# A change to a kernel

A Trainium2 kernel in Tile. Each change is traced through the code before it is run; then its result is given, and at the end why.

## The inputs

From the reference program:

~~~python
D_MODEL = 1024
BATCH = 1
SEQ = 1024
DEPTH = 1
N_HEADS = 8
N_KV_HEADS = 2
HEAD_DIM = 64
WINDOW = 128
BLOCK = 128
ATTN_Q = N_HEADS * HEAD_DIM
ATTN_KV = N_KV_HEADS * HEAD_DIM
N_BUCKETS = 32
MAX_EXACT = N_BUCKETS // 2
MAX_DISTANCE = 128
GM_WIDTH = 512
GM_GROUPS = 4
GM_GROUP_DIM = GM_WIDTH // GM_GROUPS
GM_CHUNK = 128
IN_WIDTH = ATTN_Q + 2 * ATTN_KV + 2 * GM_WIDTH + 2 * D_MODEL
N_GROUPS = 4
EXPERTS_PER_GROUP = 8
N_EXPERTS = N_GROUPS * EXPERTS_PER_GROUP
TOP_K = 2
D_EXPERT = 512
MOE_BLOCK = 128
EPS = 1e-6
NEG = -1e30
N_HEADS_DIL = 8
N_HEADS_SB = 8
D_DIL = N_HEADS_DIL * HEAD_DIM
D_SB = N_HEADS_SB * HEAD_DIM
D_MIX = D_DIL + D_SB
DILATION_PATTERNS = ((128, 1), (512, 4), (2048, 16))
SB_BLOCK = 128
N_EXPERTS_2 = N_GROUPS * EXPERTS_PER_GROUP
D_FF_EXPERT = D_MODEL // 2
NORM_EPS = 1e-6
_drawn_inputs = setup_inputs
def setup_inputs(seed=0):
    out = dict(first_inputs(seed))
    for name, value in second_inputs(seed + 1).items():
        if name != "x":
            out[name + "_2"] = value
    return out
def setup_inputs(seed=0):
    import zlib
    import numpy as np
    out = dict(_drawn_inputs(seed))
    spreads = {}
    factors = {'sinks': 8.0,
     'gm_ln_g': 3.454,
     'gm_ln_b': 3.833,
     'gm_b_s': 2.715,
     'b_router_g': 3.923,
     'b_router_e': 3.278,
     'g_mix_2': 6.825,
     'g_dil_out_2': 8.0,
     'g_sb_out_2': 8.0,
     'g_ffn_2': 4.573,
     'g_final_2': 2.868}
    for name, (base, spread) in spreads.items():
        noise = np.random.default_rng([zlib.crc32(name.encode()), seed]).standard_normal(out[name].shape)
        drawn = base * np.exp(spread * noise) if base else spread * noise
        out[name] = jnp.asarray(drawn.astype(out[name].dtype))
    for name, factor in factors.items():
        out[name] = (out[name] * factor).astype(out[name].dtype)
    return out
~~~

## The kernel

This version passes the check below. Parts that the changes do not touch are left out, as marked.

~~~python
from contextlib import ExitStack
from itertools import chain
import concourse.bass as bass
import concourse.tile as tile
from concourse import mybir
from concourse.masks import make_identity
FT = mybir.dt.float32
FR = mybir.dt.float32r
HF = mybir.dt.float16
I32 = mybir.dt.int32
AF = mybir.ActivationFunctionType
OP = mybir.AluOpType
AX = mybir.AxisListType
PSUM = bass.MemoryType.PSUM
P = 128
T = 1024
D = 1024
NB = T // P
KD = D // P
NE = 32
FE = 512
EPS = 1e-6
NEG = -1e30
U = 32
PRE, NPRE = 15, 3
CAPS = {1: (8, 7, 7, 5, 5, 4) + (3,) * 5 + (2,) * 10 + (1,) * 8 + (1, 2, 2),
        2: (7, 6, 5, 4) + (3,) * 6 + (2,) * 14 + (1,) * 5 + (1, 2, 2)}
NQ = max(-(-sum(c) // 4) for c in CAPS.values())
# ... lines 29 to 34 stand in the diff
def rev(ap):
    step, n = ap.ap[-1]
    return bass.AP(tensor=ap.tensor, offset=ap.offset + step * (n - 1), ap=[list(ap.ap[0]), [-step, n]])
FILL = {0: (1, 3, 5, 7), 1: (1, 3, 5, 7), 2: (1, 3, 5), 3: (1, 3, 5)}
class Shared:
    def __init__(self, kern, own, tags):
        self.kern, self.own, self.tags = kern, own, {t: [2 * i, 2 * i + 1] for i, t in enumerate(tags)}
    def tile(self, shape, dt, tag=None, name=None, bufs=1):
        if tag not in self.tags:
            return self.own.tile(shape, dt, tag=tag or name, name=name, bufs=bufs)
        at = self.tags[tag]
        at.reverse()
        return self.kern.held(at[1], shape, dt, name)
class Kern:
# ... lines 49 to 64 left out
    def pool(self, name, bufs=1, psum=False, side=None):
        kw = {"space": PSUM} if psum else {}
        return self.tc.tile_pool(name=name, bufs=bufs, side=side, reuse_waits="tile", **kw)
    def held(self, i, shape, dt, name):
        return self.keep.tile(shape, dt, tag=f"k{i}", name=name, bufs=1)
    def later(self, op, first, why, sync=True):
        kind = mybir.DependencyClass.Sync if sync else mybir.DependencyClass.NoSync
        self.tc.add_manual_dep(op.ins, first.ins.name, mybir.DependencyInfo(kind, mybir.DependencyReason.DATA),
                               reason=why)
    def split(self, pool, src, shape, tag, bufs=None, eng=None):
        nc = self.nc
        kw = {} if bufs is None else {"bufs": bufs}
        hi = pool.tile(shape, FR, tag=tag + "h", name=tag + "h", **kw)
        lo = pool.tile(shape, FR, tag=tag + "l", name=tag + "l", **kw)
        nc.scalar.activation(hi, src, AF.Copy)
        (eng or nc.vector).tensor_sub(lo, src, hi.bitcast(FT))
        return hi, lo
# ... lines 82 to 84 left out
        nc.tensor.matmul(ps, lh, rl, start=False, stop=False)
        nc.tensor.matmul(ps, ll, rh, start=False, stop=last)
        return o
    def rstd(self, pool, ms, tag, bufs=None):
        kw = {} if bufs is None else {"bufs": bufs}
        r = pool.tile(list(ms.shape), FT, tag=tag, name=tag, **kw)
        self.nc.gpsimd.tensor_scalar(r, ms, EPS, None, op0=OP.add)
        self.root = self.nc.gpsimd.tensor_tensor(r, r, self.mhalf[:, :ms.shape[1]], op=OP.pow)
# ... lines 93 to 97 left out
    def ada_first(self, which, p, pp, n):
        nc = self.nc
        ws = [self.ada_tile(which, p, n, 0, *divmod(m, 4)) for m in range(n)]
# ... lines 101 to 103 left out
        yield
        ps = pp.tile([P, 512], FT, tag="mm", name="mm", bufs=2)
        for h in range(4):
            for i in range(4):
                w = ws.pop(0) if ws else self.ada_tile(which, p, n, 0, h, i)
# ... lines 109 to 112 left out
        for c in range(4):
            s = slice(c * P, (c + 1) * P)
            (nc.vector.tensor_copy if c % 2 else nc.scalar.copy)(self.row0[:, s], ps[:, s])
        yield self.mod_cols0(which, pp, "mm", 2)
    def ada_rows(self, which, p, pp, rounds):
# ... lines 118 to 123 left out
        for r in rounds:
            accs = []
            for i in range(4):
                acc = p.tile([P, 512], FT, name="acc", bufs=4)
                for h in range(4):
                    wt = p.tile([P, 2, 512], FT, name="wa", bufs=3)
                    nc.sync.dma_start(wt, w[4 * r + i, :, 2 * h:2 * h + 2, :])
                    for k in range(2):
# ... lines 132 to 134 left out
                        else:
                            nc.vector.scalar_tensor_tensor(acc, wt[:, k], c, acc, op0=OP.mult, op1=OP.add)
                accs.append(acc)
                yield
# ... lines 139 to 142 left out
            yield
    def mod_store(self, which, p, r, ps):
        nc = self.nc
        if r == 0:
            for i in range(4):
                o = slice(32 * i, 32 * i + 1)
# ... lines 149 to 154 left out
        for i in range(4):
            n, o = 4 * r + i, slice(32 * i, 32 * i + 1)
            nc.gpsimd.dma_start(b[o], self.a[f"brow{which}"][n:n + 1, :])
            nc.vector.tensor_add(row[o], ps[o], b[o])
            if n in (8, 9):
                nc.gpsimd.dma_start(g[o], self.a[f"gffn{which}"][n - 8:n - 7, :])
                nc.vector.scalar_tensor_tensor(row[o], row[o], 1.0, g[o], op0=OP.add, op1=OP.mult)
# ... lines 162 to 164 left out
        ps = pp.tile([P, 512], FT, tag=tag, name="mfps", bufs=bufs)
# ... lines 166 to 169 left out
    def mod_first(self, which, sums):
# ... lines 171 to 177 left out
        nc.vector.scalar_tensor_tensor(ab[:, 0, :], ab[:, 0, :], 1.0, bg[:, 2], op0=OP.add, op1=OP.mult)
# ... lines 179 to 220 left out
        ps = pp.tile([P, 512], FT, tag=tag, name="mcps")
# ... lines 222 to 225 left out
    def mod_row(self, pool, which, j, name, after=None, t=None):
        t = pool.tile([P, D], FT, name=name) if t is None else t
        mod = self.scr(f"mod{which}", [12, 512])
        o = self.row = self.nc.sync.dma_start(t, bcast(mod[2 * j:2 * j + 2, :].rearrange("a b -> (a b)")))
        if after is not None:
            self.later(o, after, "blocks first")
        return t
    def gemm(self, pp, w, x, evac, halves=(0, 1), after=None):
        for half in halves:
            s = slice(half * 512, half * 512 + 512)
            ps = pp.tile([P, 512], FT, tag="mm", name="mm", bufs=2)
            for k in range(KD):
                o = self.mm3(ps, w[0][:, k, :], w[1][:, k, :], x[0][:, k, s], x[1][:, k, s], k == 0, k == KD - 1)
                if k == 0 and after is not None:
                    self.later(o, after, "evenly among the scores", False)
            evac(half, ps)
    def granule(self, pool, src, bufs=2, after=None, eng=None):
        raw = pool.tile([P, KD, P], FT, tag="graw", name="graw", bufs=2)
        self.load = self.nc.sync.dma_start(raw, src)
        if after is not None:
            self.later(self.load, after, "urgent loads first", False)
        return self.split(pool, raw, [P, KD, P], "g", bufs, eng if after is None else self.nc.gpsimd)
    def put_q(self, qs, half, ps):
        nc = self.nc
        s = slice(half * 512, half * 512 + 512)
        for h in range(2):
            a, o = slice(64 * h, 64 * h + 64), slice(64 - 64 * h, 128 - 64 * h)
            nc.scalar.activation(qs[h][a, s], ps[a], AF.Copy, scale=0.125)
            nc.vector.scalar_tensor_tensor(qs[h][o, s], ps[a], 0.125, qs[h][a, s].bitcast(FT),
                                           op0=OP.mult, op1=OP.subtract)
    def put_k(self, kh, kl, half, ps, after=None):
        nc = self.nc
        s = slice(half * 512, half * 512 + 512)
        for h in range(2):
            a, o = slice(64 * h, 64 * h + 64), slice(64 - 64 * h, 128 - 64 * h)
            nc.scalar.activation(kh[h][a, s], ps[a], AF.Copy)
            nc.vector.tensor_sub(kl[h][a, s], ps[a], kh[h][a, s].bitcast(FT))
            for t in (kh, kl):
                copy = nc.gpsimd.tensor_copy(t[h][o, s], t[h][a, s])
                if after is not None:
                    self.later(copy, after, "norm first", False)
    def put_v(self, pool, pp, vt, half, ps):
        nc = self.nc
        v = pool.tile([P, 512], FT, name="vT", bufs=1)
        nc.scalar.activation(v, ps, AF.Copy)
        pt = pp.tile([P, 4, P], FT, tag="tp", name="tp", bufs=2)
# ... lines 272 to 290 stand in the diff
        with self.pool("t5f") as p, self.pool("t5fps", 1, psum=True) as pp:
            n = 93
            pos = p.tile([n, 2, 11], I32, name="pos")
            for j in range(2):
                nc.sync.dma_start(pos[:, j], a["positions"][0, j:j + T - 1].rearrange("(p f) -> p f", p=n))
            ahead()
            df = p.tile([n, 11], I32, name="df")
            nc.gpsimd.tensor_tensor(df, pos[:, 1], pos[:, 0], op=OP.subtract)
            ne = p.tile([n, 11], FT, name="ne")
# ... lines 300 to 302 left out
            ps = pp.tile([P, 512], FT, name="ps")
# ... lines 304 to 326 left out
    def t5_tables(self, rows, after):
# ... lines 328 to 330 left out
        for h, row in enumerate(rows):
            self.later(nc.sync.dma_start(flat[h], row), after, "urgent loads first")
# ... lines 333 to 336 left out
    def t5_general(self, tall):
        nc, tc, a = self.nc, self.tc, self.a
        with self.pool("tg") as p:
# ... lines 340 to 342 left out
            for n in range(NB):
# ... lines 344 to 350 left out
                nc.gpsimd.tensor_tensor(d, q.to_broadcast([P, 256]), k, op=OP.subtract)
# ... lines 352 to 369 left out
                nc.gpsimd.affine_select(acc, acc, pattern=[[0, 8], [-1, 256]], base=128, channel_multiplier=1,
                                        compare_op=OP.is_ge, fill=NEG)
                nc.gpsimd.affine_select(acc, acc, pattern=[[0, 8], [1, 256]], base=-1, channel_multiplier=-1,
                                        compare_op=OP.is_ge, fill=NEG)
                for c in range(4):
                    nc.gpsimd.dma_start(tall[1 + n, c], acc[:, c::4, :])
    def dense1(self):
        nc, tc, a = self.nc, self.tc, self.a
        self.cs = {}
        st = {n: ExitStack() for n in ("h", "v", "u", "w", "g", "ya", "yb", "wo")}
        hp = st["h"].enter_context(self.pool("hT1", side="right"))
        wp = Shared(self, st["w"].enter_context(self.pool("w1")), ("graw", "gh", "gl"))
        gp = st["g"].enter_context(self.pool("g1ps", 2, psum=True))
        hh = hp.tile([P, KD, T], FR, name="hh")
        hl = hp.tile([P, KD, T], FR, name="hl")
        tall = self.scr("t5all", [9, 4, P, 2, 256])
        with self.pool("ld") as lp:
            xs = {}
            first = self.ada_first(1, lp, gp, 8)
            def load(b):
                xs[b] = lp.tile([P, D], FT, name="x", bufs=4)
                nc.sync.dma_start(xs[b], a["x"][b * P:(b + 1) * P, :])
# ... lines 392 to 398 left out
            with self.pool("ln1") as p, self.pool("ln1ps", 1, psum=True) as pp:
                rows = [p.tile([P, 384], FT, name=f"row{h}") for h in range(8)]
                xT = p.tile([P, KD, T], FT, name="xT")
                self.t5_rows(p, gp, *self.t5, rows)
                for b in range(4):
                    self.norm_raw(p, pp, xs[b], b, xT)
                for b in range(4, NB):
                    load(b)
                for b in range(4, NB):
                    self.norm_raw(p, pp, xs[b], b, xT)
                ab = next(first)
                for half in range(2):
                    self.modulate(p, xT, ab, hh, hl, half)
                ws = [self.granule(wp, a["w_in1"][8]), self.granule(wp, a["w_in1"][9], after=self.last)]
# ... lines 413 to 415 left out
        ya = [yap.tile([P, 4, T], FR, name=f"ya{j}") for j in range(2)]
# ... lines 417 to 419 left out
        self.sliding(wp, gp, up, ws, hh, hl, ya, flag, tall, v)
        ybp = st["yb"].enter_context(self.pool("yb"))
        yb = [ybp.tile([P, 4, T], FR, name=f"yb{j}") for j in range(2)]
        self.gating(wp, gp, up, hh, hl, v, yb)
        st["u"].close()
        st["v"].close()
        mT = self.scr("mergedT", [KD, P, T])
        with self.pool("mg") as p, self.pool("mgps", 1, psum=True) as pp:
# ... lines 428 to 432 left out
            def gates(j):
                for i in range(2):
                    t = sg[i, j] = p.tile([P, T], FT, name="sg", bufs=4)
                    w = self.granule(wp, a["w_in1"][14 + 8 * i + j])
                    def evac(half, ps, t=t):
                        nc.scalar.activation(t[:, half * 512:half * 512 + 512], ps, AF.Sigmoid)
                    self.gemm(gp, w, (hh, hl), evac)
                    step()
            def weights(j):
                raw = wp.tile([P, KD, P], FT, tag="graw", name="graw", bufs=2)
                nc.sync.dma_start(raw, a["w_ab"][j].rearrange("p i k n -> p (i k) n"))
                pw[j] = self.split(wp, raw, [P, KD, P], "g", 2)
            def merge(j, half, last=False):
                s = slice(half * 512, half * 512 + 512)
                m = p.tile([P, 512], FT, name="m", bufs=2)
                for i, yy in enumerate((ya, yb)):
                    po = gp.tile([P, 512], FT, tag="mm", name="mm", bufs=2)
# ... lines 450 to 481 left out
            g1 = self.mod_row(p, 1, 2, "g1", t=p.tile([P, 2, 512], FT, name="wa", bufs=3).rearrange("p k n -> p (k n)"))
            for b in (2, 3):
                t = slice(b * P, (b + 1) * P)
                raw = p.tile([P, 4, P], FT, tag="acc", name="mraw", bufs=4)
                nc.sync.dma_start(raw, mT[0:4, :, t].rearrange("k p t -> p k t"))
                xt = done[b] = self.held(b - 2, [P, D], FT, "xn")
                nc.sync.dma_start(xt, a["x"][t, :])
                m = [p.tile([P, 4, P], FR, tag="acc", name=f"m{n}", bufs=4) for n in "hl"]
                y = [p.tile([P, 512], FT, tag="m", name="y", bufs=2) for i in range(2)]
                ps = [gp.tile([P, 512], FT, tag="mm", name="mm", bufs=2) for i in range(2)]
                self.block(m, y, ps, raw, wo[0], g1, None, xt, xt, nc.gpsimd.tensor_add)
# ... lines 493 to 496 left out
    def out_weights(self):
        t = self.exU.tile([P, 2, 4, D], FR, tag="gu", name="wo", bufs=2)
        return t[:, 0], t[:, 1]
    def load_out(self, raw, wo, w, k, scale=None):
# ... lines 501 to 503 left out
        hi, lo = wo[0][:, k, :], wo[1][:, k, :]
        nc.scalar.activation(hi, raw, AF.Copy, scale=1.0 if scale is None else scale)
        if scale is not None:
            nc.vector.scalar_tensor_tensor(lo, raw, scale, hi.bitcast(FT), op0=OP.mult, op1=OP.subtract)
        else:
            (nc.gpsimd if k % 3 == 1 else nc.vector).tensor_sub(lo, raw, hi.bitcast(FT))
    def sliding(self, wp, gp, up, ws, hh, hl, ya, flag, tall, v):
        nc, tc, a = self.nc, self.tc, self.a
        with self.pool("sl") as p, self.pool("slps", 2, psum=True) as pp:
# ... lines 513 to 515 left out
            kh = [p.tile([P, T], FR, name=f"kh{j}") for j in range(2)]
            kl = [p.tile([P, T], FR, name=f"kl{j}") for j in range(2)]
            vt = p.tile([P, NB, P], FT, name="vt")
            head = self.last
            puts = (lambda half, ps: self.put_k(kh, kl, half, ps), lambda half, ps: self.put_v(p, pp, vt, half, ps))
            for halves in ((0,), (1,)):
                for w, put in zip(ws, puts):
                    self.gemm(gp, w, (hh, hl), put, halves)
            def queries(c):
                q = qs[c] = [p.tile([P, T], FR, name=f"qs{j}", bufs=2) for j in range(2)]
                w = self.granule(wp, a["w_in1"][10 + c], after=None if c else head)
                for half in range(2):
                    yield lambda after: self.gemm(gp, w, (hh, hl), lambda h, ps: self.put_q(q, h, ps), (half,), after)
            def gates(n):
                w = self.granule(wp, a["w_in1"][n])
                def evac(half, ps):
                    g = up.tile([P, 512], FT, tag="u", name="gv", bufs=4)
                    nc.scalar.activation(g, ps, AF.Copy)
# ... lines 534 to 537 left out
                for half in range(2):
                    yield lambda after: self.gemm(gp, w, (hh, hl), evac, (half,), after)
            qs = {}
# ... lines 541 to 545 left out
            for c in range(4):
                for n in range(NB):
                    bt = p.tile([P, 2, 256], FT, name="bt", bufs=2)
                    nc.sync.dma_start(bt, tall[bass.ds(flag * (n + 1), 1), c].rearrange("o p j k -> p (o j) k"))
                    k0, k1 = max(0, (n - 1) * P), (n + 1) * P
                    nk, b0 = k1 - k0, 256 - (k1 - k0)
                    ps = pp.tile([P, 2, 256], FT, tag="sc", name="sc", bufs=3)
                    s = p.tile([P, 2, 256], FT, name="s", bufs=4)
                    st = p.tile([P, 6, 2], FT, name="st", bufs=3)
                    for j in range(2):
                        q = qs[c][j][:, n * P:(n + 1) * P]
                        nc.tensor.matmul(ps[:, j, :nk], q, kh[j][:, k0:k1], start=True, stop=False)
                        o = nc.tensor.matmul(ps[:, j, :nk], q, kl[j][:, k0:k1], start=False, stop=True)
                        nc.vector.tensor_tensor_reduce(s[:, j, :nk], ps[:, j, :nk], bt[:, j, b0:], 1.0, NEG,
                                                       OP.add, OP.max, st[:, 0, j:j + 1])
# ... lines 561 to 577 left out
                    nc.scalar.activation(pT[:, :, :m], pt[:, :, :m], AF.Copy)
# ... lines 579 to 591 left out
    def gating(self, wp, gp, p, hh, hl, v, yb):
        nc, tc, a = self.nc, self.tc, self.a
        with self.pool("gtps", 2, psum=True) as pp:
# ... lines 595 to 601 left out
            ws = p.tile([P, 4, P], FT, name="ws")
# ... lines 603 to 612 left out
                st = p.tile([P, 6], FT, name="st", bufs=2)
# ... lines 614 to 642 left out
        for half, (y, ps) in enumerate(zip(ys, pss)):
# ... lines 644 to 651 left out
    def out_proj(self, which, mT, wo, x, rs, done=()):
# ... lines 653 to 661 left out
        xs = self.xs = dict(done)
        with self.pool("oin") as pi, self.pool("o") as p, self.pool("ops", 2, psum=True) as pp:
# ... lines 664 to 676 left out
                m = [pi.tile([P, 4, P], FR, name=f"m{n}", bufs=2) for n in "hl"]
# ... lines 678 to 680 left out
            if which == 1:
                raws = {}
                for b in range(NB):
# ... lines 684 to 688 left out
                    if b == 0:
                        g1 = self.mod_row(p, which, 2, "g1")
# ... lines 691 to 699 left out
            else:
# ... lines 701 to 706 left out
                g1 = self.mod_row(p, which, 2, "g1")
# ... lines 708 to 743 left out
    def load_expert(self, which, e, n, d=None):
# ... lines 745 to 750 left out
        cuts = 2 if n == NE - 1 else 1
# ... lines 752 to 758 left out
    def moe(self, which, first):
        nc, tc = self.nc, self.tc
        V = nc.vector
# ... lines 762 to 764 left out
        puts = []
        pp = self.exps
# ... lines 767 to 775 left out
                ps = pp.tile([P, 2, P], FT, name="ps", bufs=3)
# ... lines 777 to 786 left out
                py = pp.tile([P, 2 * P], FT, name="py", bufs=3)
# ... lines 788 to 842 left out
    def router_setup(self, p, pp, which, after, tmp, more):
# ... lines 844 to 860 left out
        rt["A"] = self.mod_row(p, which, 4, "rA", after)
        B = self.mod_row(p, which, 3, "rB0", after, tmp)
        rt["B"] = p.tile([P, D], FT, name="rB")
# ... lines 864 to 872 left out
        rt["hp"] = self.scr(f"hp{which}", [T, D])
        rt["xT"] = p.tile([P, KD, P], FT, name="rxT")
        return rt
    def router_block(self, p, pp, rt, b, xn, h):
# ... lines 877 to 879 left out
        for i in range(2):
            s = slice(512 * i, 512 * i + 512)
            sq = pp.tile([P, 512], FT, tag="sq", name="sq", bufs=1)
            nc.scalar.activation(sq, xn[:, s], AF.Square, scale=1.0 / 32, accum_out=ms[:, i:i + 1])
# ... lines 884 to 887 left out
        nc.gpsimd.tensor_scalar(rs, ms[:, 0:1], ms[:, 1:2], EPS, op0=OP.add, op1=OP.add)
        nc.gpsimd.tensor_tensor(rs, rs, self.mhalf[:, 0:1], op=OP.pow)
        xT = rt["xT"]
        for g in range(2):
# ... lines 892 to 897 left out
            else:
                nc.scalar.activation(xT[:, 4 * g:4 * g + 4, :], ps, AF.Copy)
# ... lines 900 to 902 left out
        nc.vector.scalar_tensor_tensor(rt["L"][:, b, :], pl[:, :36], rs, rt["bias"], op0=OP.mult, op1=OP.add)
        if last:
            nc.scalar.activation(h, h, AF.Copy, scale=rs)
            nc.gpsimd.tensor_add(h, h, rt["B"])
        else:
            nc.vector.scalar_tensor_tensor(h, h, rs, rt["B"], op0=OP.mult, op1=OP.add)
        rt["put"] = nc.sync.dma_start(rt["hp"][b * P:(b + 1) * P, :], h)
        for lo, hi in ((0, NB - 3), (NB - 3, NB)):
            if b == hi - 1:
                self.picks(p, rt, lo, hi)
    def picks(self, p, rt, lo, hi):
        V = self.nc.vector
        n = hi - lo
        L, down = rt["L"][:, lo:hi], self.rk["down"]
        f = lambda shape, name: p.tile(shape, FT, name=f"q{lo}_" + name)
# ... lines 918 to 926 left out
        d = rt["d"][:, lo:hi]
# ... lines 928 to 932 left out
        V.tensor_reduce(sel, pr.rearrange("p b g i -> p b i g"), axis=AX.X, op=OP.add)
        V.tensor_reduce(mx, sel, axis=AX.X, op=OP.max)
        V.tensor_sub(sel, sel, B3(mx, 8))
        o1 = first(sel, 8, "a")
        V.scalar_tensor_tensor(sel, o1, NEG, sel, op0=OP.mult, op1=OP.add)
        m2 = rt["m2"][:, lo:hi]
        V.tensor_reduce(m2, sel, axis=AX.X, op=OP.max)
        V.tensor_sub(sel, sel, B3(m2, 8))
        o2 = first(sel, 8, "b")
        M = rt["M"][:, :, lo:hi]
        for k, o in enumerate((o1, o2)):
# ... lines 944 to 949 left out
    def route_in(self, p, pp, rt):
        nc, cp, which = self.nc, self.cp, rt["which"]
        V = nc.vector
# ... lines 953 to 957 left out
        pc = pp.tile([P, 2 * P], FT, tag="py", name="pc", bufs=3)
        for b in range(NB):
            nc.tensor.matmul(pc[:, :NE], one, M[:, 2, b, :], start=(b == 0), stop=(b == NB - 1))
        pre = pp.tile([P, NB, NE], FT, tag="py", name="pre", bufs=3)
# ... lines 962 to 971 left out
        V.tensor_tensor(l0, mine, cap, op=OP.is_ge)
        V.tensor_add(s0, mine, base)
        V.scalar_tensor_tensor(s0, l0, float(FAR), s0, op0=OP.mult, op1=OP.add)
        V.tensor_mul(own, M[:, 0:2, :, PRE:PRE + NPRE], s0.unsqueeze(1).to_broadcast([P, 2, NB, NPRE]))
        sl = f([P, 2 * NB], "sl0")
        V.tensor_reduce(sl, own.rearrange("p k b e -> p (k b) e"), axis=AX.X, op=OP.add)
# ... lines 978 to 982 left out
        V.scalar_tensor_tensor(cr, pc[:NE, :NE], float(NE), er, op0=OP.mult, op1=OP.add)
        V.tensor_copy(cr[:, PRE:PRE + NPRE], kp)
        V.tensor_tensor_reduce(tm, cr, i32, 1.0, 0.0, OP.mult, OP.add, kc[:, 0:1])
        V.tensor_scalar(tm, cr, kc[:, 0:1], None, op0=OP.is_gt)
        V.tensor_reduce(kc[:, 1:2], tm, axis=AX.X, op=OP.add)
        V.tensor_scalar(X, it[:NE, :NE], kc[:, 1:2], None, op0=OP.is_equal)
        dg = f([NE, 2, NE], "dg")
        for j in range(2):
            V.tensor_tensor_reduce(tm, X, rc[:, j, :], 1.0, 0.0, OP.mult, OP.add, kc[:, 2 + j:3 + j])
            V.tensor_scalar(dg[:, j, :], i32, kc[:, 2 + j:3 + j], None, op0=OP.mult)
        pb = pp.tile([P, 3, NE], FT, tag="py", name="pb", bufs=3)
# ... lines 994 to 1001 left out
        V.tensor_tensor(late, pre, ex_(1), op=OP.is_ge)
        V.tensor_add(S, pre, ex_(0))
        V.scalar_tensor_tensor(S, late, float(FAR), S, op0=OP.mult, op1=OP.add)
# ... lines 1005 to 1007 left out
        V.tensor_reduce(sl, S2.rearrange("p k b e -> p (k b) e"), axis=AX.X, op=OP.add)
# ... lines 1009 to 1014 left out
        V.tensor_reduce(pg, ex, axis=AX.X, op=OP.add)
# ... lines 1016 to 1019 left out
        V.tensor_scalar(w2, e2, 1.0, None, op0=OP.add)
# ... lines 1021 to 1023 left out
        spill = V.tensor_tensor_reduce(tm, pc[:NE, :NE], i32, 1.0, 0.0, OP.mult, OP.add, kc[:, 4:5])
        self.later(spill, table, "slots first", False)
        V.tensor_sub(kc[:, 4:5], kc[:, 4:5], kc[:, 3:4])
        V.tensor_scalar(kc[:, 4:5], kc[:, 4:5], 0.0, float(P - 1), op0=OP.max, op1=OP.add)
        ki = f([NE, 1], "ki", I32)
        V.tensor_copy(ki, kc[:, 4:5])
        V.tensor_single_scalar(ki, ki, 7, op=OP.arith_shift_right)
# ... lines 1031 to 1043 left out
        V.tensor_scalar(kc[:, 5:6], kc[:, 5:6], float(P), kc[:, 3:4], op0=OP.mult, op1=OP.subtract)
# ... lines 1045 to 1048 left out
        V.scalar_tensor_tensor(S, S, float(FAR), late, op0=OP.subtract, op1=OP.mult)
        V.tensor_mul(S2, M2, S.unsqueeze(1).to_broadcast([P, 2, NB, NE]))
        over = cp.tile([P, 2 * NB], FT, name="over")
        V.tensor_reduce(over, S2.rearrange("p k b e -> p (k b) e"), axis=AX.X, op=OP.add)
        V.tensor_scalar(over, over, float(FAR), None, op0=OP.add)
        self.rt = {"spill": (spill, o), "g0": g0, "s0": s0, "gx": gx, "sx": sx, "order": order, "more": more, "over": over, "wts": wts, "hp": rt["hp"]}
    def slot_table(self, p, pp, sl, n, gx, sx, add=0.0):
        nc = self.nc
        V = nc.vector
# ... lines 1058 to 1060 left out
        V.tensor_scalar(si[:, 0], sl, add, None, op0=OP.add)
# ... lines 1062 to 1070 left out
        for g in range(2):
            m = slice(NB * g, NB * g + NB)
# ... lines 1073 to 1078 left out
        V.scalar_tensor_tensor(t1, pt[:, :n], -1.0, t1, op0=OP.add, op1=OP.add)
        V.tensor_scalar(t2, pt[:, :n], float(T), -float(T), op0=OP.is_gt, op1=OP.mult)
        V.tensor_add(gx, t1, t2)
        return V.tensor_copy(sx, t1)
    def combine(self, p, pp, which, b, xt):
        nc = self.nc
        wts = self.rt["wts"]
        y = self.scr(f"y{which}", [2 * T, D])
        for k in range(2):
            ys = p.tile([P, D], FT, name="cy", bufs=6)
            self.yload = nc.sync.dma_start(ys, y[k * T + b * P:k * T + (b + 1) * P, :])
            nc.vector.scalar_tensor_tensor(xt, ys, wts[:, b, k:k + 1], xt, op0=OP.mult, op1=OP.add)
        return self.rms(p, pp, xt, "c")
    def reload(self, p, which):
        for b in range(2):
            self.xs[b] = p.tile([P, D], FT, name=f"cx{b}")
            self.nc.sync.dma_start(self.xs[b], self.scr(f"xa{which}", [T, D])[b * P:(b + 1) * P, :])
    def rms(self, p, pp, x, tag):
        ms = p.tile([P, 1], FT, name=tag + "ms", bufs=3)
        sq = pp.tile([P, D], FT, tag="sq", name="sq", bufs=1)
        self.nc.scalar.activation(sq, x, AF.Square, scale=1.0 / 32, accum_out=ms)
        return self.rstd(p, ms, tag + "rs", 3)
    def dense2(self):
        nc, tc, a = self.nc, self.tc, self.a
        st = {n: ExitStack() for n in ("h", "w", "g", "q", "a", "wo")}
        x2, xp = self.scr("x2", [T, D]), self.scr("xp", [T, D])
        oT = self.scr("oT", [KD, P, T])
        hp = st["h"].enter_context(self.pool("hT2", side="right"))
        wp = st["w"].enter_context(self.pool("w2"))
        gp = st["g"].enter_context(self.pool("g2ps", 2, psum=True))
        qp = st["q"].enter_context(self.pool("qk"))
        hh = hp.tile([P, KD, T], FR, name="hh")
        hl = hp.tile([P, KD, T], FR, name="hl")
        ab = self.ab2
        ws = [self.granule(wp, a["w_in2"][j], 3, eng=nc.gpsimd) for j in (1, 0)]
        with self.pool("ln2") as p, self.pool("ln2ps", 1, psum=True) as pp:
            p.tile([P, 4, 2 * P], FT, name="ht", bufs=1)
            fg = p.tile([P, D], FT, name="fg")
            nc.sync.dma_start(fg, bcast(a["final_g"]))
            self.reload(p, 1)
            for b in range(NB):
                xt = self.xs[b]
                rs = self.combine(p, pp, 1, b, xt)
                nc.vector.scalar_tensor_tensor(xt, xt, rs, fg, op0=OP.mult, op1=OP.mult)
                self.norm_T(p, pp, xt, self.rms(p, pp, xt, "n"), b, ab, hh, hl)
                if b == V_AT:
                    ws.append(self.granule(wp, a["w_in2"][2], 3, self.yload))
            for b in range(NB):
                self.later(nc.sync.dma_start(x2[b * P:(b + 1) * P, :], self.xs[b]), self.yload, "x", False)
        raw = lambda: wp.tile([P, KD, P], FT, tag="graw", name="graw", bufs=2)
        jobs = [(k, i) for k in range(2) for i in range(4)]
        ss = self.cp.tile([P, 2, NB], FT, name="ss")
# ... lines 1131 to 1137 stand in the diff
            if i == 3:
                nc.vector.tensor_scalar(ss[:, kind], ss[:, kind], 1.0 / 512, None, op0=OP.mult)
                rs[kind] = self.rstd(self.cp, ss[:, kind], f"ors{kind}")
            if n + 1 < len(jobs):
                nxt = self.pair_qkv(qp, pp, wp, gp, hh, hl, *jobs[n + 1])
            if n + 2 == len(jobs):
                st["h"].close()
                go = self.cp.tile([P, KD], FT, name="go")
                nc.scalar.dma_start(go, a["goutcol"])
                self.exU = st["wo"].enter_context(self.pool("exU2", side="right"))
                wod, wo = self.out_weights(), self.out_weights()
                for k in range(4):
                    self.load_out(raw(), wod, a["w_out2"][k * P:(k + 1) * P], k, go[:, k:k + 1])
            held = nxt
        self.half_out(wp, qp, gp, oT, wod, x2, xp, rs[0])
        for k in range(4):
            self.load_out(raw(), wo, a["w_out2"][(4 + k) * P:(5 + k) * P], k, go[:, 4 + k:5 + k])
        for n in ("a", "q", "g", "w"):
            st[n].close()
        self.out_proj(2, oT[4:8], [wo], xp, rs[1])
# ... lines 1158 to 1167 stand in the diff
            nc.sync.dma_start(raw, oT[0:4, :, 2 * c * P:(2 * c + 2) * P].rearrange("k p t -> p k t"))
            mh, ml = self.split(wp, raw, [P, 4, 2 * P], "g", 3)
            for d in range(2):
                b = 2 * c + d
                t = slice(b * P, (b + 1) * P)
                xt = xs[b % 4]
                nc.sync.dma_start(xt, x[t, :])
                for half in range(2):
                    s = slice(half * 512, half * 512 + 512)
                    ps = gp.tile([P, 512], FT, tag="mm", name="mm", bufs=2)
                    for k in range(4):
                        self.mm3(ps, mh[:, k, d * P:(d + 1) * P], ml[:, k, d * P:(d + 1) * P], wo[0][:, k, s],
                                 wo[1][:, k, s], k == 0, k == 3)
                    y = ys[:, half]
# ... lines 1182 to 1241 stand in the diff
                        V.tensor_scalar(ke[:, :n], be[:, :n], -1.0, 1.0, op0=OP.mult, op1=OP.add)
                    V.memset(s[:, n:n + 1], 1.0)
                    V.tensor_tensor_scan(out=rev(s[:, :n]), data0=rev(ke[:, :n]), data1=rev(ke[:, :n]),
                                         initial=1.0, op0=OP.mult, op1=OP.bypass)
                    V.tensor_mul(be[:, :n], be[:, :n], s[:, 1:n + 1])
                    s = be
                pT = p.tile([P, NB, P], FT, name="pT", bufs=4)
                for g in range((qb + 4) // 4):
                    pt = pp.tile([P, 4, P], FT, tag="tp", name="tp", bufs=2)
                    m = min(4, qb + 1 - 4 * g)
                    for c in range(m):
                        kb = 4 * g + c
                        nc.tensor.transpose(pt[:, c, :], s[:, kb * P:(kb + 1) * P], self.ident)
                    nc.scalar.activation(pT[:, 4 * g:4 * g + m], pt[:, :m], AF.Copy)
                pTs.append(pT)
            for kb in range(qb + 1):
                for j in range(2):
                    nc.tensor.matmul(po[64 * j:64 * j + 64, :], vt[:, kb, 64 * j:64 * j + 64], pTs[j][:, kb, :],
                                     start=(kb == 0), stop=(kb == qb))
            nc.scalar.activation(oT[:, qb * P:(qb + 1) * P], po, AF.Copy)
# ... lines 1262 to 1268 stand in the diff
            nc.tensor.matmul(pq[32 * g:32 * g + 32, :], self.ones[:, :32], sq[:, 256 * g:256 * g + 256],
                             start=True, stop=True)
        if i == 0:
            self.sums = p.tile([P, 256], FT, name="sums", bufs=1)
            V.tensor_copy(self.sums, pq)
        else:
            V.tensor_add(self.sums, self.sums, pq)
        if i == 3:
            pc = pp.tile([P, P], FT, tag="po", name="pc", bufs=1)
# ... lines 1278 to 1280 left out
            V.tensor_copy(ss[:, kind].rearrange("p (g c) -> p c g", c=2),
                          pc[:, :NB].rearrange("p (c g) -> p c g", c=2))
    def norm_raw(self, p, pp, x, b, xT):
# ... lines 1284 to 1286 left out
        for g in range(2):
# ... lines 1288 to 1294 left out
            else:
                nc.scalar.activation(o, ps, AF.Copy)
    def modulate(self, p, xT, ab, hh, hl, half):
        nc = self.nc
        s = slice(half * 512, half * 512 + 512)
        for k in range(KD):
            A, B = ab[:, 0, k:k + 1], ab[:, 1, k:k + 1]
            nc.scalar.activation(hh[:, k, s], xT[:, k, s], AF.Identity, bias=B, scale=A)
            nc.vector.tensor_scalar(xT[:, k, s], xT[:, k, s], A, B, op0=OP.mult, op1=OP.add)
            nc.vector.tensor_sub(hl[:, k, s], xT[:, k, s], hh[:, k, s].bitcast(FT))
    def norm_T(self, p, pp, x, rs, b, ab, hh, hl, bufs=1):
# ... lines 1306 to 1312 left out
        if b % 2 == 1:
            t = slice((b - 1) * P, (b + 1) * P)
            for g in range(2):
                ht = p.tile([P, 4, 2 * P], FT, name="ht", bufs=bufs)
                for i in range(4):
                    k = 4 * g + i
                    nc.scalar.activation(ht[:, i, :], self.nT[g][:, i].rearrange("p a t -> p (a t)"), AF.Identity,
                                         bias=ab[:, 1, k:k + 1], scale=ab[:, 0, k:k + 1])
                h = hh[:, 4 * g:4 * g + 4, t]
                nc.vector.tensor_copy(h, ht)
                nc.vector.tensor_sub(hl[:, 4 * g:4 * g + 4, t], ht, h.bitcast(FT))
    def finish(self):
        nc, tc, a = self.nc, self.tc, self.a
        with self.pool("fin", side="right") as p, self.pool("finps", 1, psum=True) as pp:
            p.tile([P, D], FT, name="cy", bufs=6)
            fg = p.tile([P, D], FT, name="fg")
            nc.sync.dma_start(fg, bcast(a["gfinal2"]))
            self.reload(p, 2)
            for b in range(NB):
                xt = self.xs[b]
# ... lines 1333 to 1335 left out
def order_of(caps):
    left, got = list(range(NE - NPRE)), list(range(NE - NPRE, NE))
    done = sum(caps[r] for r in got) * 6.1
    while left:
        n = len(got)
# ... lines 1341 to 1343 left out
        got.append(r)
        done = max(done, (n - 2) * 19.3) + caps[r] * 6.1
    return got
# ... lines 1347 to 1354 left out
def arrays_of(i):
    import numpy as np
    f = lambda n: np.ascontiguousarray(np.asarray(i[n]))
    col = lambda v: v.reshape(-1, P).T
# ... lines 1359 to 1366 left out
    for w, g in ((1, "norm1_g"), (2, "g_mix_2")):
        b = o[f"brow{w}"].reshape(-1)
        o[f"mod0_{w}"] = np.stack([col(b[:D]), col(b[D:2 * D]), col(f(g)[0])], 1)
# ... lines 1370 to 1396 left out
    o["t5_mask"] = np.where(ok, 0, NEG).astype(np.float32)
    dl = (np.arange(P)[:, None] + 896) - np.arange(T)[None]
# ... lines 1399 to 1401 left out
    o["dil"] = np.where(n > 0, tab, NEG).astype(np.float32)
# ... lines 1403 to 1405 left out
def build(tc, aps, out, phases=("d1", "m1", "d2", "m2"), given=None):
    nc = tc.nc
    scratch = dict(given or {})
    def scr(name, shape):
        if name not in scratch:
            scratch[name] = nc.dram_tensor("s_" + name, shape, FT, kind="Internal").ap()
# ... lines 1412 to 1414 left out
def kernel(**inputs):
# ... lines 1416 to 1420 left out
    for name, v in arrays_of(inputs).items():
        arrays[f"in_{name}_dram"] = v
        aps[name] = nc.dram_tensor(f"in_{name}_dram", v.shape, mybir.dt.from_np(v.dtype), kind="ExternalInput").ap()
    out = nc.dram_tensor("out_0_dram", (T, D), FT, kind="ExternalOutput").ap()
# ... lines 1425 to 1427 left out
    return r.results[0]["out_0_dram"].reshape(1, T, D)
~~~

## The check

Each version is built for the chip and then run in the instruction-level simulator with its race detector on. The run must end, and the outputs must be finite and agree with the reference within bounds. A version can fail by a data race, a semaphore race, a deadlock, NaN or inf, wrong values, a read of memory that it has not written, or a refusal by the build. The simulator fills memory that was never written with NaN and refuses most reads of bytes that still belong to an earlier tile. Tile gives a tile its slot at its first write; tiles of one tag take their slots in the order in which the code first writes them, while other ready work may be reordered; a deadlock over slots is found when the kernel is built. The race detector takes semaphore waits and drains, with what follows from them, as order. Queue order serves between TensorE's matmuls and transposes, except in the row-tile case below; on another engine it does not order a compute instruction's write after an earlier compute instruction's read, whatever the distance. It also counts as data races, when nothing orders them, two engines on one PSUM bank and 32-partition quadrant, reads included; two matmuls from different row tiles of one tiling mode into one bank and quadrant; and two Pool instructions in which different Q7 cores both read or both write the same 16 partitions, the cores being counted from each operand's start partition. A wait on an engine's compute instruction covers its earlier compute instructions. Most reads of SBUF or PSUM bytes last written under another tensor's name are refused, padding included.

## Change 1, to the kernel above

~~~diff
--- before.py
+++ after.py
@@ -29,6 +29,7 @@
 NOV = 48
 FAR = 1 << 20
 V_AT = 3
+NU = 5
 LATE = {1: (2, 3, 5), 2: (2, 3, 4, 5, 6, 7)}
 def bcast(ap, n=P):
     return bass.AP(tensor=ap.tensor, offset=ap.offset, ap=[[0, n]] + [list(a) for a in ap.ap])
@@ -272,19 +273,23 @@
         for i in range(4):
             nc.tensor.transpose(pt[:, i, :], v[:, i * P:(i + 1) * P], self.ident)
         nc.vector.tensor_copy(vt[:, 4 * half:4 * half + 4, :], pt)
-    def scores(self, pp, qs, kh, kl, qb):
-        nc = self.nc
+    def put_parts(self, hi, lo, half, ps, scale=1.0):
+        nc = self.nc
+        s = slice(half * 512, half * 512 + 512)
+        nc.scalar.activation(hi[:, s], ps, AF.Copy, scale=scale)
+        nc.vector.scalar_tensor_tensor(lo[:, s], ps, scale, hi[:, s].bitcast(FT), op0=OP.mult, op1=OP.subtract)
+    def scores(self, pp, held, qb):
+        nc = self.nc
+        qh, ql, kh, kl = held[:4]
         n = (qb + 1) * P
-        cuts = [(0, n)] if n <= 512 else [(0, n // 2), (n // 2, n)]
-        got = []
-        for c0, c1 in cuts:
-            sc = pp.tile([P, 512], FT, tag="sc", name="sc", bufs=3)
-            o = sc[:, :c1 - c0]
-            q = qs[:, qb * P:(qb + 1) * P]
-            nc.tensor.matmul(o, q, kh[:, c0:c1], start=True, stop=False)
-            nc.tensor.matmul(o, q, kl[:, c0:c1], start=False, stop=True)
-            got.append((o, c0, c1 - c0))
-        return got
+        t = slice(qb * P, (qb + 1) * P)
+        for c0, c1 in [(0, n)] if n <= 512 else [(0, n // 2), (n // 2, n)]:
+            sc = [pp.tile([P, 512], FT, tag="sc", name="sc", bufs=3)[:, :c1 - c0] for j in range(2)]
+            for m, (q, k) in enumerate(((qh, kh), (qh, kl), (ql, kh))):
+                for j in range(2):
+                    r = slice(64 * j, 64 * j + 64)
+                    nc.tensor.matmul(sc[j], q[r, t], k[r, c0:c1], start=(m == 0), stop=(m == 2))
+            yield c0, c1 - c0, sc
     def t5_flag(self, ahead):
         nc, tc, a = self.nc, self.tc, self.a
         flag = self.cp.tile([1, 2], I32, name="t5flag")
@@ -1131,7 +1136,7 @@
         rs = [None, None]
         p = st["a"].enter_context(self.pool("at"))
         pp = st["a"].enter_context(self.pool("atps", 1, psum=True))
-        held = self.pair_qkv(qp, pp, wp, gp, hh, hl, *jobs[0], self.root, ws)
+        held = self.pair_qkv(qp, pp, wp, gp, hh, hl, *jobs[0], ws)
         for n, (kind, i) in enumerate(jobs):
             nxt = None
             self.pair(p, pp, held, kind, i, oT[4 * kind + i], ss)
@@ -1158,10 +1163,10 @@
         st["wo"].close()
     def half_out(self, wp, qp, gp, oT, wo, x, xp, rs):
         nc = self.nc
-        g1 = qp.tile([P, D], FT, tag="qs0", name="g1", bufs=1)
+        g1 = qp.tile([P, D], FT, tag="qh", name="g1", bufs=1)
         nc.scalar.dma_start(g1, bcast(self.scr("mod2", [12, 512])[4:6, :].rearrange("a b -> (a b)")))
-        xs = [qp.tile([P, D], FT, tag=t, name="xs", bufs=1) for t in ("qs1", "kh0", "kh1", "kl0")]
-        ys = qp.tile([P, 2, 512], FT, tag="kl1", name="ys", bufs=1)
+        xs = [qp.tile([P, D], FT, tag=t, name="xs", bufs=1) for t in ("ql", "kh", "kl")] + [qp.tile([P, D], FT, tag="vt", name="xs", bufs=2)]
+        ys = qp.tile([P, 2, 512], FT, tag="vt", name="ys", bufs=2)
         for c in range(4):
             raw = wp.tile([P, KD, P], FT, tag="graw", name="graw", bufs=2).rearrange("p k n -> p (k n)").rearrange(
                 "p (k n) -> p k n", k=4)
@@ -1182,60 +1187,66 @@
                     nc.vector.scalar_tensor_tensor(y, ps, rs[:, b:b + 1], g1[:, s], op0=OP.mult, op1=OP.mult)
                     nc.gpsimd.tensor_add(xt[:, s], xt[:, s], y)
                 nc.gpsimd.dma_start(xp[t, :], xt)
-    def pair_qkv(self, p, pp, wp, gp, hh, hl, kind, i, after=None, ws=None):
+    def pair_qkv(self, p, pp, wp, gp, hh, hl, kind, i, ws=None):
         a = self.a
         g0 = 12 * kind + 3 * i
         if i % 2:
             new = lambda n, name: self.held(n, [P, T], FR, name)
         else:
             new = lambda n, name: p.tile([P, T], FR, name=name, bufs=1)
-        qs, kh, kl = ([new(2 * n + j, f"{m}{j}") for j in range(2)] for n, m in enumerate(("qs", "kh", "kl")))
+        qh, ql, kh, kl = (new(n, m) for n, m in enumerate(("qh", "ql", "kh", "kl")))
         vt = p.tile([P, NB, P], FT, name="vt", bufs=2)
         ws = ws or [self.granule(wp, a["w_in2"][g0 + j], 3) for j in (1, 0, 2)]
-        puts = (lambda half, ps: self.put_k(kh, kl, half, ps, after),
-                lambda half, ps: self.put_q(qs, half, ps),
+        puts = (lambda half, ps: self.put_parts(kh, kl, half, ps),
+                lambda half, ps: self.put_parts(qh, ql, half, ps, 0.125),
                 lambda half, ps: self.put_v(wp, pp, vt, half, ps))
         for halves in ((0,), (1,)):
             for w, put in zip(ws, puts):
                 self.gemm(gp, w, (hh, hl), put, halves)
-        return qs, kh, kl, vt
+        return qh, ql, kh, kl, vt
     def pair(self, p, pp, held, kind, i, o_dram, ss):
         nc, tc, a = self.nc, self.tc, self.a
         V = nc.vector
-        qs, kh, kl, vt = held
+        vt = held[4]
         oT = p.tile([P, T], FT, name="oT", bufs=1)
         if kind == 0:
             tb = []
             for j in range(2):
-                t = p.tile([P, T], FT, tag="u", name="tb", bufs=4)
+                t = p.tile([P, T], FT, tag="u", name="tb", bufs=NU)
                 nc.sync.dma_start(t, a["dil"][2 * i + j])
                 tb.append(t)
         for qb in range(NB):
             n = (qb + 1) * P
             po = pp.tile([P, P], FT, tag="po", name="po", bufs=1)
             pTs = []
+            ss_ = [p.tile([P, T + 1], FT, name="s", bufs=4) for j in range(2)]
+            if kind == 0:
+                sts = [p.tile([P, 6], FT, name="st", bufs=6) for j in range(2)]
+            else:
+                bes = [p.tile([P, T], FT, tag="u", name="be", bufs=NU) for j in range(2)]
+            for m, (k0, c, sc) in enumerate(self.scores(pp, held, qb)):
+                for j in range(2):
+                    if kind == 0:
+                        V.tensor_tensor_reduce(ss_[j][:, k0:k0 + c], sc[j],
+                                               tb[j][:, T - n + k0:T - n + k0 + c], 1.0, NEG, OP.add, OP.max,
+                                               sts[j][:, m:m + 1])
+                    else:
+                        nc.scalar.activation(bes[j][:, k0:k0 + c], sc[j], AF.Sigmoid)
             for j in range(2):
-                parts = self.scores(pp, qs[j], kh[j], kl[j], qb)
-                s = p.tile([P, T + 1], FT, name="s", bufs=3)
+                s = ss_[j]
                 if kind == 0:
-                    st = p.tile([P, 6], FT, name="st", bufs=3)
-                    for m, (o, k0, c) in enumerate(parts):
-                        V.tensor_tensor_reduce(s[:, k0:k0 + c], o,
-                                               tb[j][:, T - n + k0:T - n + k0 + c], 1.0, NEG, OP.add, OP.max,
-                                               st[:, m:m + 1])
-                    if len(parts) == 2:
+                    st = sts[j]
+                    if m:
                         V.tensor_max(st[:, 0:1], st[:, 0:1], st[:, 1:2])
                     V.tensor_scalar(st[:, 2:3], st[:, 0:1], -1.0, None, op0=OP.mult)
                     nc.scalar.activation(s[:, :n], s[:, :n], AF.Exp, bias=st[:, 2:3], accum_out=st[:, 3:4])
                     V.reciprocal(st[:, 4:5], st[:, 3:4])
                     V.tensor_scalar(s[:, :n], s[:, :n], st[:, 4:5], None, op0=OP.mult)
                 else:
-                    be = p.tile([P, T], FT, tag="u", name="be", bufs=4)
-                    for o, k0, c in parts:
-                        nc.scalar.activation(be[:, k0:k0 + c], o, AF.Sigmoid)
+                    be = bes[j]
                     nc.gpsimd.affine_select(be[:, n - P:n], be[:, n - P:n], pattern=[[-1, P]], base=-1,
                                             channel_multiplier=1, compare_op=OP.is_ge, fill=0.0)
-                    ke = p.tile([P, T], FT, tag="u", name="ke", bufs=4)
+                    ke = p.tile([P, T], FT, tag="u", name="ke", bufs=NU)
                     if qb > 4:
                         nc.scalar.activation(ke[:, :n], be[:, :n], AF.Copy, scale=-1.0, bias=1.0)
                     else:
@@ -1262,7 +1273,7 @@
             if qb % 4 == 3:
                 s = slice((qb - 3) * P, (qb + 1) * P)
                 nc.gpsimd.dma_start(o_dram[:, s], oT[:, s])
-        sq = p.tile([P, T + 1], FT, tag="s", name="sq", bufs=3)
+        sq = p.tile([P, T + 1], FT, tag="s", name="sq", bufs=4)
         nc.scalar.activation(sq[:, :T], oT, AF.Square)
         pq = pp.tile([P, 256], FT, tag="po", name="pq", bufs=1)
         for g in range(4):
~~~

### Trace

1. Hunks in order.
- `NU = 5`: slot count of tag "u" in pool "at", formerly 4.
- `put_parts` writes `hi`, `lo` [128, 512] from PSUM on all partitions. `scores` becomes a generator: two "sc" PSUM tiles per cut (bufs 3), three K=64 matmuls per head on partitions `64*j:64*j+64`.
- `dense2`: the `self.root` argument is dropped.
- `half_out`: tags become qh, ql, kh, kl, vt (twice, bufs 2).
- `pair_qkv`: four [128, 1024] FR tiles in place of six; `put_k` and `put_q` are replaced.
- `pair`: "s" bufs 4, "st" bufs 6, "u" bufs 5; both heads' tiles are made ahead of the cut loop; `m` is tested after the loop.
- `sq`: tag "s" bufs 4.

2. Arithmetic. The old `put_q` stacked q-hi over q-lo in `qs[h]`, and `put_k` copied k to both halves, so the two matmuls gave all four products. The new list `((qh, kh), (qh, kl), (ql, kh))` omits only ql·kl, a product of two rounding residues. The printed tail of `mm3` has the same form: `lh, rl` then `ll, rh` with stop. Head h sits at `ps[64h:64h+64]` in the old code, and `put_parts` keeps it on those partitions, which `r = slice(64*j, 64*j+64)` selects. The scale 0.125 goes on both parts of q: `lo = ps*scale - hi`; for k the scale is 1.0. The values stay the same to rounding.

3. Is `put_parts` legal? The activation reads PSUM and writes FR SBUF, the form of `put_q`. The `scalar_tensor_tensor` has one PSUM input and one SBUF input, all at partition 0; only one tensor comes from PSUM. The ScalarE read and the VectorE read of bank `ps` are ordered, because `lo` reads `hi`, which the activation writes. Halves 0 and 1 cover columns 0:1024 of all four tiles before their readers.

4. Matmul operands. For j = 0: lhsT `q[0:64, t]` is [64, 128], rhs `k[0:64, c0:c1]`, output [128, c]. For j = 1 both start at partition 64. The Trainium skill, "TensorE: Matmul & The Clock Gate", says the row position follows the operands' start partition and the column position the output's, at 0/32/64/96; 64 and 0 qualify. Widths: qb 0 gives 128, qb 3 gives 512, qb 4 gives cuts 0:320 and 320:640, qb 7 gives 0:512 and 512:1024. All fit one bank. A restriction on K=64 for float32r: the Trainium skill does not say, so this stays open as a build risk.

5. Do two row tiles meet in one bank? The Trainium skill, "PSUM — Partial Sum Buffer", warns that different row tiles must not write one bank and quadrant at once. Within a cut, `sc[0]` takes only row tile 0 and `sc[1]` only row tile 64; they are two live tiles in two banks. Across cuts the three slots rotate between heads. If slots go round in turn: qb 0 uses 0, 1; qb 1 uses 2, 0; qb 2 uses 1, 2. Slot 0 thus passes from row tile 0 to row tile 64. The new tile's first write needs the old tile released, after its reader, `tensor_tensor_reduce` or the Sigmoid. That reader waited by semaphore on the old tile's `stop` matmul. The chain is matmul, reader, next matmul, all by waits; the later matmuls of the new tile follow in queue order within their own row tile. The hand-over is ordered.

6. Accumulation flags. Issue order is m0j0, m0j1, m1j0, and so on. Each `start=(m == 0)` clears bits only in its own bank, so interleaving the groups disturbs neither.

7. "sc" slots. At qb 4, cut 0 holds A0, A1; cut 1 takes the third slot for B0 and needs A0's slot for B1. The generator yields before cut 1 is traced, and A0's reader needs only its `ss_[0]` and `sts[0]` slots, or `bes[0]`. PSUM use is unchanged: sc 3, tp 2, po 1, mm 2, eight banks.

8. "s" and "st". Per qb, kind 0 holds two "s" tiles of four; older ones are released by the transposes, which need only tp and pT. "st" holds two of six. For kind 1 `ss_[j]` is first written at `V.memset(s[:, n:n+1], 1.0)`, j in order. `sq` at the end finds all earlier tiles released. No cycle arises.

9. "u" slots, kind 1. Write order per qb: be0, be1, ke0, ke1, at most four of one qb, with five slots. Can the next qb's tiles starve this one? First writes keep code order, so the next be0 follows ke1. Sequence for qb 0 and 1: be0, be1, ke0, ke1, be0', then be1' needs one release. ke0 frees after the scan, which needs `ss_[0]`; be0 frees after its transposes. Neither depends on qb 1. At the switch from job (0,3) to (1,0), two `tb` tiles are live: be0, be1, ke0 fit in the other three, ke1 comes when a `tb` or ke0 is released. Kind 0 to kind 0: two old and two new `tb`, four of five.

10. `if m:` after the loop. `m` is rebound to the cut index by `enumerate` each qb. But within `for j`, the later line `m = min(4, qb + 1 - 4 * g)` rebinds `m` in the same function during j = 0. For j = 1, `m` is the value from the last g, at least 1: qb 0 gives 1, qb 1 gives 2, qb 2 gives 3, qb 3 gives 4, qb 4 gives 1. So for j = 1 `if m:` is always true.

11. Consequence. For j = 0 the test is right. For j = 1 and qb 4 to 7 it is also right, there being two cuts. For j = 1 and qb 0 to 3 there is one cut, so only `sts[1][:, 0:1]` is written. `V.tensor_max(st[:, 0:1], st[:, 0:1], st[:, 1:2])` then reads column 1, which no instruction has written in this tile. This first occurs at job (0,0), qb 0, j = 1. The slot lies in pool "at", opened after "hT1", "ln2" and many earlier pools have used SBUF, so these four bytes were most likely last written under another tensor's name, a read the simulator refuses. At later jobs the case is firm: qb 4 to 7 write column 1 of earlier "st" tiles in these six slots, and job (0,1) at qb 0 reads it. Were the bytes virgin at the first occurrence, this would still be a read of memory that the kernel has not written.

12. `half_out`. `g1` and `xs[0:3]` reuse [128, 1024] four-byte slots last used by job (1,2). For "vt": job (1,3) holds one slot; `ys` is first written at b 0 and takes the other; `xs[3]` is first written at b 3, after job (1,3), traced earlier, releases its `vt`. Sizes are 4 KiB each. No deadlock.

13. Removed order and space. `after=self.root` only ordered the Pool copies of `put_k`, which are gone here; `sliding` still calls `put_k` and `put_q`. Space: "u" +4 KiB, "s" about +4 KiB, "qk" −8 KiB; net near zero.

14. Weighing. Step 11 holds on every schedule and comes in the first attention block of `dense2`. The open item of step 4 is a possible earlier refusal only. The forecast is a refused read of `st[:, 1:2]`.

Verdict before the run: it reads memory that it has not written, or goes out of bounds (chance of passing: 4 in 100).

### Result

The version read memory that it had not written, or went out of bounds.

~~~text
RuntimeError: Attempt to read data for sbuf tensor st_14151 (id: 1333) accessed memory that's potentially conflicting with
  - yq1_7063 (line 736, 
~~~

## Trying a fix

Steps 10 and 11 found this. `st_14151` (id 1333) is most likely head 1's "st" tile; `yq1_7063` (line 736) earlier owned its bytes; the message is cut there. The test needs a value that the transpose loop cannot rebind: `qb > 3`, exactly when `scores` makes two cuts.

~~~diff
--- before.py
+++ after.py
@@ -1237,5 +1237,5 @@
                 if kind == 0:
                     st = sts[j]
-                    if m:
+                    if qb > 3:
                         V.tensor_max(st[:, 0:1], st[:, 0:1], st[:, 1:2])
                     V.tensor_scalar(st[:, 2:3], st[:, 0:1], -1.0, None, op0=OP.mult)
~~~

With `qb > 3`, `V.tensor_max` runs only at qb 4 to 7, where both heads have written columns 0 and 1. No tile, slot count or written instruction order changes otherwise, and the build has already accepted the K=64 matmuls, space and slots. A race or wrong value later in `dense2` could still have been hidden, such as between row tiles sharing an "sc" slot, but the hand-over passes through a reader's waits. Chance of passing: 88 in 100.

The patched version passed the check.

The run confirms that `qb > 3` closes the refused read and that nothing else stops the check; the patched version was not run on a chip. The patch cures the fault: `V.tensor_max` now runs only at qb 4 to 7, where both heads write `st[:, 1:2]`. It adds no order and gives up no part of the change.

## Why change 1 failed

The check refuses bytes last written under another tensor's name; the missing write comes from the code. The earlier kernel was protected by `len(parts) == 2`. On a chip (not run) the stale value would join the softmax shift: a value below the row maximum changes nothing, a moderately larger one cancels in the normalisation, and a far larger one underflows the row sum, so correctness would hang on leftover bytes.

The trace in hindsight. Steps 10 and 11 decided the case and hold. Step 11 guessed that the bytes had an earlier owner; the message confirms it. The patched version differs by one line and passed, so the build accepts the K=64 FR matmuls left open in step 4 and the slot counts of steps 7, 8, 9 and 12, and the race detector accepts the hand-over of step 5. The trace named no second fault, and the run shows none.

To carry over. When a test reads a leftover loop variable, list every assignment to that name between the loop and the test, on each trip of the enclosing loop. Then check that everything read under the test is written on the trips where it is true.
